# A change to a kernel

A Trainium2 kernel in raw Bass for eight cores. Each change is traced through the code before it is run; then its result is given, and at the end why.

## The inputs

From the reference program:

~~~python
D_MODEL = 1024
BATCH = 8
SEQ = 2048
DEPTH = 1
GRID_W = 64
CTX_LEN = 256
LRU_WIDTH = 1024
LRU_HEADS = 8
LRU_HEAD_DIM = LRU_WIDTH // LRU_HEADS
LRU_C = 8.0
CONV_WIDTH = 4
CONV_PAD_LEFT = 2
CONV_PAD_RIGHT = CONV_WIDTH - 1 - CONV_PAD_LEFT
FOURIER_WIDTH = 512
FOURIER_GROUPS = 4
FOURIER_GROUP_DIM = FOURIER_WIDTH // FOURIER_GROUPS
N_BRANCHES = 2
IN_COLS = 2 * LRU_WIDTH + FOURIER_WIDTH + N_BRANCHES * D_MODEL
D_FF = 4 * D_MODEL
N_MOD = 6
EPS = 1e-6
POS_MAX_PERIOD = 10000.0
def setup_inputs(seed: int = 0) -> dict:
    key = jax.random.key(seed)
    ks = jax.random.split(key, 24)
    f32 = jnp.float32
    nrm = lambda k, shape, fan_in: jax.random.normal(k, shape, f32) * (fan_in ** -0.5)
    u = jax.random.uniform(ks[12], (DEPTH, 2, LRU_WIDTH), f32, minval=0.9, maxval=0.999)
    s = u ** (1.0 / LRU_C)
    lam = jnp.log(s) - jnp.log1p(-s)
    return {
        "x": jax.random.normal(ks[0], (BATCH, SEQ, D_MODEL), f32),
        "c": jax.random.normal(ks[1], (BATCH, D_MODEL), f32),
        "ctx": jax.random.normal(ks[2], (BATCH, CTX_LEN, D_MODEL), f32),
        "c_ctx": jax.random.normal(ks[3], (D_MODEL,), f32),
        "w_mod": nrm(ks[4], (DEPTH, D_MODEL, N_MOD * D_MODEL), D_MODEL),
        "b_mod": 0.01 * jax.random.normal(ks[5], (DEPTH, N_MOD * D_MODEL), f32),
        "g_mix": 1.0 + 0.05 * jax.random.normal(ks[6], (DEPTH, D_MODEL), f32),
        "w_in": nrm(ks[7], (DEPTH, D_MODEL, IN_COLS), D_MODEL),
        "conv_w": nrm(ks[8], (DEPTH, CONV_WIDTH, LRU_WIDTH), CONV_WIDTH),
        "conv_b": 0.01 * jax.random.normal(ks[9], (DEPTH, LRU_WIDTH), f32),
        "w_a": nrm(ks[10], (DEPTH, 2, LRU_HEADS, LRU_HEAD_DIM, LRU_HEAD_DIM), LRU_HEAD_DIM),
        "b_a": 0.01 * jax.random.normal(ks[11], (DEPTH, 2, LRU_WIDTH), f32),
        "w_x": nrm(ks[13], (DEPTH, 2, LRU_HEADS, LRU_HEAD_DIM, LRU_HEAD_DIM), LRU_HEAD_DIM),
        "b_x": 0.01 * jax.random.normal(ks[14], (DEPTH, 2, LRU_WIDTH), f32),
        "lam": lam,
        "w_lru_out": nrm(ks[15], (DEPTH, LRU_WIDTH, D_MODEL), LRU_WIDTH),
        "w_f_out": nrm(ks[16], (DEPTH, FOURIER_WIDTH, D_MODEL), FOURIER_WIDTH),
        "w_out": nrm(ks[17], (DEPTH, D_MODEL, D_MODEL), D_MODEL),
        "g_mlp": 1.0 + 0.05 * jax.random.normal(ks[18], (DEPTH, D_MODEL), f32),
        "w1": nrm(ks[19], (DEPTH, D_MODEL, D_FF), D_MODEL),
        "w2": nrm(ks[20], (DEPTH, D_FF, D_MODEL), D_FF),
        "g_final": 1.0 + 0.05 * jax.random.normal(ks[21], (D_MODEL,), f32),
    }
~~~

## The kernel

This version passes the check below. Parts that the changes do not touch are left out, as marked.

~~~python
import math
import numpy as np
import ml_dtypes
from contextlib import ExitStack
import concourse.bass as bass
import concourse.mybir as mybir
from concourse.bass_utils import run_bass_kernel_spmd
F32 = mybir.dt.float32
BF16 = mybir.dt.bfloat16
AF = mybir.ActivationFunctionType
ALU = mybir.AluOpType
T = 2048
D = 1024
CT = 256
TL = CT + T
# ... lines 16 to 18 left out
GMOD1, GMOD1C, GMOD2, HGT1 = 0, 8, 16, 24
HBA, HBX, HCS, NQ, QQ, EPSC = 32, 48, 64, 80, 81, 82
V_C, V_CC, V_BM, V_GMIX, V_GMLP, V_CW, V_CB, V_BA, V_BX, V_LAM, V_GF = 0, 8, 16, 64, 72, 80, 112, 120, 136, 152, 168
XOFF = [0] + [CT + b * 512 for b in range(4)]
BLEN = [CT, 512, 512, 512, 512]
DOFF = [XOFF, [T] + [b * 512 for b in range(4)]]
BO = (2, 3, 0, 1)
MODN = (1, 3, 3, 3, 2, 2, 2, 0)
UG2 = ((0,), (1,), (2,), (3,), (4,), (5, 6), (7,), ())
FO_C = ((), (0,), (1,), (2,), (3,), (4,), (6,), ())
# ... lines 29 to 34 stand in the diff
    def din(name, shape, dt=F32):
        return nc.dram_tensor(name, shape, dt, kind="ExternalInput").ap()
    x_d = din("x", [4, 128, 8, 512])
    ctx_d = din("ctx", [128, 8, CT])
    pos_d = din("pos", [128, 384])
# ... lines 40 to 49 left out
    w1_d = din("w1", [8, 128, 4, 8, 128])
# ... lines 51 to 58 left out
    x1_d = nc.dram_tensor("x1_scr", [4, 128, 8, 512], F32, kind="Internal").ap()
    banks = [nc.alloc_psum_tensor("bank%d" % i, [128, 512], F32) for i in range(8)]
# ... lines 61 to 64 left out
    def at(name, shape, dt, off):
        n = 2 if dt == BF16 else 4
        for s in shape[1:]:
            n *= s
        assert off % 32 == 0 and off + n <= limit, "%s ends %d over" % (name, off + n - limit)
        return nc.alloc_sbuf_tensor_at(name, shape, dt, offset=off)
# ... lines 71 to 78 left out
    hv = keep("hv", [128, 96], F32)
    ones = keep("ones", [128, 128], F32)
    siluc = keep("siluc", [128, 16], BF16)
    modL = keep("modL", [128, 48], F32)
# ... lines 83 to 86 left out
    hT = keep("hT", [128, 4, 8, 512], BF16)
    R1 = cursor[0]
    R2 = R1 + 64 * KB + 128
    yt = at("yt", [128, 4, 16, 512], BF16, R1)
    xb = [at("xb0", [128, 8, 512], F32, R2 + 40 * KB), at("xb1", [128, 8, 512], F32, R2 + 56 * KB),
          at("xb2", [128, 8, 512], F32, R1), at("xb3", [128, 8, 512], F32, R1 + 16 * KB)]
    xcb = at("xcb", [128, 8, CT], F32, R2 + 72 * KB)
    wma = [at("wma%d" % b, [128, 8, 512], BF16, R1 + (32 + 8 * b) * KB) for b in range(4)]
    pos = at("pos", [128, 384], F32, R2 + 88 * KB)
    rs = [at("rs%d" % i, [128, 512], F32, R2 + (90 + 2 * i) * KB) for i in range(2)]
# ... lines 97 to 99 left out
    Z = at("Z", [128, 8, 4, 256], BF16, R1 + 32 * KB)
# ... lines 101 to 124 left out
    thr, aa = [], []
# ... lines 126 to 129 left out
    mult = [at("mult%d" % d, [128, TL], BF16, o + d * 2 * TL) for d in range(2)]
    o += 4 * TL
    thi = [at("thi%d" % d, [128, TL], BF16, o + d * 2 * TL) for d in range(2)]
# ... lines 133 to 144 left out
    umid = at("umid", [128, 4], BF16, o + 2112)
    wg1 = at("wg1_s", [128, 8, 8, 128], BF16, R2)
# ... lines 147 to 153 stand in the diff
    sq2 = [at("sq2%d" % i, [128, 512], F32, o + (2 + 2 * i) * KB) for i in range(2)]
    acc2 = at("acc2", [128, 512], F32, o + 6 * KB)
    rs2 = at("rs2", [128, 512], F32, o + 8 * KB)
    xn2 = [at("xn2%d" % i, [128, 512], F32, o + (10 + 2 * i) * KB) for i in range(2)]
    pos2 = at("pos2", [128, 384], F32, o + 14 * KB)
    w1 = at("w1_s", [128, 32, 8, 128], BF16, R1)
    hid = at("hid", [128, 32, 512], BF16, R2)
    w2 = at("w2_s", [128, 8, 32, 128], BF16, R2 + 32 * KB)
    x2a = [at("x2a%d" % b, [128, 4, 512], F32, off_h + b * 8 * KB) for b in range(4)]
    x2b = at("x2b", [128, 4, 512], F32, R2 + 96 * KB)
    sq3 = at("sq3", [128, 512], F32, off_hc)
    acc3 = at("acc3", [128, 512], F32, off_hc + 2048)
    es = ExitStack()
    def sem(name):
        return es.enter_context(nc.semaphore(name))
    d_vec, d_pos, d_id, d_four = sem("d_vec"), sem("d_pos"), sem("d_id"), sem("d_four")
    d_x = [sem("d_x%d" % i) for i in range(5)]
    d_wma = [sem("d_wma%d" % i) for i in range(4)]
    d_wf = [sem("d_wf%d" % i) for i in range(4)]
    d_tab = [sem("d_tab%d" % i) for i in range(2)]
    d_wx, d_wy, d_wgt, d_wg2, d_wfo, d_wmb = sem("d_wx"), sem("d_wy"), sem("d_wgt"), sem("d_wg2"), sem("d_wfo"), sem("d_wmb")
    d_wg1 = [sem("d_wg1%d" % i) for i in range(4)]
    d_wlru = [sem("d_wlru%d" % i) for i in range(4)]
# ... lines 177 to 191 stand in the diff
    pe_p, pe_q, pe_ny, a_p, a_ny, v_yf = sem("pe_p"), sem("pe_q"), sem("pe_ny"), sem("a_p"), sem("a_ny"), sem("v_yf")
    pe_f, v_f, a_dg = sem("pe_f"), sem("v_f"), sem("a_dg")
    pe_g, a_g, a_exp, p_sq, a_mult = sem("pe_g"), sem("a_g"), sem("a_exp"), sem("p_sq"), sem("a_mult")
    v_t1, v_bt, v_h, v_hs, p_yl = sem("v_t1"), sem("v_bt"), sem("v_h"), sem("v_hs"), sem("p_yl")
    pe_g2, a_g2, pe_fo, v_t2 = sem("pe_g2"), sem("a_g2"), sem("pe_fo"), sem("v_t2")
    pe_uy, a_uy, pe_mm, v_mm = sem("pe_uy"), sem("a_uy"), sem("pe_mm"), sem("v_mm")
# ... lines 198 to 207 stand in the diff
        ring.append((s, n))
    mods = 0
# ... lines 210 to 233 left out
    def yv(h):
        return yt[:, :, h, :]
    def sp_prog(e):
        e.dma_start(out=vecs[:], in_=vecs_d).then_inc(d_vec, 16)
        e.dma_start(out=pos[:], in_=pos_d).then_inc(d_pos, 16)
        e.dma_start(out=xb[0][:], in_=x_d[2]).then_inc(d_x[0], 16)
        e.dma_start(out=xb[1][:], in_=x_d[3]).then_inc(d_x[1], 16)
        e.wait_ge(d_wma[2], 16)
        e.dma_start(out=xb[2][:], in_=x_d[0]).then_inc(d_x[2], 16)
        e.dma_start(out=xb[3][:], in_=x_d[1]).then_inc(d_x[3], 16)
        e.dma_start(out=xcb[:], in_=ctx_d).then_inc(d_x[4], 16)
# ... lines 245 to 247 left out
        e.dma_start(out=odd[:], in_=odd_d).then_inc(d_four, 16)
        e.wait_ge(a_h, 24)
# ... lines 250 to 271 stand in the diff
                    e.wait_ge(v_fin, 8 * (b - 1) + 2 * (i + 1))
                    xx = x2a[b - 1] if i < 2 else x2b
                    j = 2 * (i % 2)
                    e.dma_start(out=out_d[b - 1][:, 2 * i:2 * i + 2, :], in_=xx[:, j:j + 2, :]).then_inc(d_out[i], 16)
# ... lines 276 to 278 left out
            e.dma_start(out=x2a[b][:], in_=x1_d[b][:, 0:4, :]).then_inc(d_x1r[0], 16)
            e.dma_start(out=x2b[:], in_=x1_d[b][:, 4:8, :]).then_inc(d_x1r[1], 16)
        for i in range(4):
            e.wait_ge(v_fin, 24 + 2 * (i + 1))
            xx = x2a[3] if i < 2 else x2b
# ... lines 284 to 287 left out
    def pe_prog(e):
        def norm_sum(n):
            w = CT if n == 4 else 512
            if n >= 2:
                e.wait_ge(a_rt, n - 1)
            for i in range(2):
                e.wait_ge(v_red, 2 * n + i + 1)
                ins = e.matmul(banks[6 + n % 2][:, 0:w], lhsT=ones[:], rhs=red[i][:, 0:w], start=i == 0, stop=i == 1)
                ins.then_inc(pe_sum, 1)
        def in_four(n):
            for g in range(4):
# ... lines 299 to 306 left out
                for k in range(8):
                    if g == 0:
                        e.wait_ge(a_h, 8 * n + k + 1)
                    ins = e.matmul(banks[i % 4][:], lhsT=wf[g][:, k, :], rhs=hT[:, BO[n], k, :], start=k == 0, stop=k == 7)
# ... lines 311 to 351 left out
        def seq_dft(n):
# ... lines 353 to 370 left out
            if kb == 1:
                e.wait_ge(a_p, n + 1)
                for i in range(8):
                    ins = e.matmul(banks[6][:, 0:1], lhsT=Z[:, i, g, 0:128], rhs=alt[:, 0:1], start=i == 0, stop=i == 7)
# ... lines 375 to 393 left out
        def gate2(dc):
            e.wait_ge(d_wg2, 16 * (dc + 1))
            for b in range(4):
                bank = bank_for("g2", 4 * dc + b)
                for k in range(8):
                    ins = e.matmul(bank[:], lhsT=wg2[:, k, :], rhs=hT[:, b, k, :], start=k == 0, stop=k == 7)
                ins.then_inc(pe_g2, 1)
        def four_out(dc, b):
# ... lines 402 to 404 left out
            for k in range(4):
                ins = e.matmul(bank[:], lhsT=wfo[:, k, :], rhs=yfT[:, k, b * 512:(b + 1) * 512], start=k == 0, stop=k == 3)
            ins.then_inc(pe_fo, 1)
        def in_y(h):
            e.wait_ge(d_wy, 16 * (h + 1))
            for b in range(4):
                bank = bank_for("uy", 4 * h + b)
                for k in range(8):
                    ins = e.matmul(bank[:], lhsT=wy[:, k, :], rhs=hT[:, b, k, :], start=k == 0, stop=k == 7)
                ins.then_inc(pe_uy, 1)
        def mod_rest(i):
            e.wait_ge(d_wmb, 16 * (i + 1))
            bank = bank_for("mod", i)
            for c in range(2):
                for k in range(8):
                    ins = e.matmul(bank[:, c:c + 1], lhsT=wmb[:, c, k, :], rhs=siluc[:, k:k + 1], start=k == 0, stop=k == 7)
            ins.then_inc(pe_mm, 1)
# ... lines 422 to 427 stand in the diff
                    e.wait_ge(a_g1, i - 1)
                elif i == 0:
                    e.wait_ge(v_f, 80)
                for k in range(8):
                    ins = e.matmul(banks[4 + i % 2][:], lhsT=wg1[:, dc, k, :], rhs=hT[:, b, k, :], start=k == 0, stop=k == 7)
                ins.then_inc(pe_g1, 1)
# ... lines 434 to 439 stand in the diff
                if b == 0 and dc % 2 == 0:
                    e.wait_ge(d_wlru[dc // 2], 16)
                if i >= 2:
                    e.wait_ge(v_tm, i - 1)
                for k in range(8):
                    ins = e.matmul(banks[i % 2][:], lhsT=wlru[:, dc, k, :], rhs=yt[:, b, k, :], start=k == 0, stop=k == 7)
                ins.then_inc(pe_l, 1)
        def out_proj(b):
            for j in range(8):
# ... lines 449 to 453 left out
                for k in range(8):
                    if j == 0:
                        e.wait_ge(v_mg, 8 * b + k + 1)
                    ins = e.matmul(banks[2 + i % 2][:], lhsT=wout[:, j, k, :], rhs=mg[:, k, :], start=k == 0, stop=k == 7)
                ins.then_inc(pe_o, 1)
        def sum2(b):
            if b == 0:
                e.wait_ge(a_uy, 32)
                e.wait_ge(v_mm, 16)
            if b >= 2:
                e.wait_ge(a_rt2, b - 1)
            e.wait_ge(v_acc2, 7 * (b + 1))
# ... lines 466 to 473 stand in the diff
                e.wait_ge(v_tm, 32)
                e.wait_ge(a_g1, 32)
# ... lines 476 to 482 stand in the diff
            if b == 0:
                e.wait_ge(d_w2[j], 16)
            if i >= 3:
                e.wait_ge(v_2, i - 2)
            elif i == 0:
                e.wait_ge(v_x1, 32)
# ... lines 489 to 495 stand in the diff
            if b == 0:
                e.wait_ge(a_rt2, 4)
            else:
                e.wait_ge(a_rt3, b)
            e.wait_ge(v_acc3, 7 * (b + 1))
            e.matmul(banks[7][:], lhsT=ones[:], rhs=acc3[:], start=True, stop=True).then_inc(pe_s3, 1)
        e.wait_ge(v_ones, 1)
        norm_sum(0)
        norm_sum(1)
        e.wait_ge(a_pre, 1)
        for b in range(4):
            e.wait_ge(d_wma[b], 16)
            for j in range(4):
                for k in range(8):
                    ins = e.matmul(banks[b][:, 2 * j:2 * j + 2], lhsT=wma[b][:, k, j * 128:(j + 1) * 128],
                                   rhs=siluc[:, k:16:8], start=k == 0, stop=k == 7)
# ... lines 512 to 524 stand in the diff
        e.wait_ge(d_four, 48)
        e.wait_ge(a_rt, 5)
# ... lines 527 to 536 left out
        for q in range(4):
            ins = e.matmul(banks[7][0:1, q * 128:(q + 1) * 128], lhsT=umid[:, q:q + 1], rhs=fcm[:, 0:128], start=True,
# ... lines 539 to 576 left out
        gate1(0)
        gate1(1)
# ... lines 579 to 593 stand in the diff
                up(b, f)
                if f == 3:
                    if b == 0:
                        sum2(3)
# ... lines 598 to 602 left out
    def act_prog(e):
        def squares(n):
            src = xcb if n == 4 else xb[n]
            w = CT if n == 4 else 512
            for i in range(2):
# ... lines 608 to 614 stand in the diff
        def root(n):
            w = CT if n == 4 else 512
# ... lines 617 to 624 stand in the diff
            for k in range(8):
                if k % 4 == 0:
                    e.wait_ge(v_xn, 2 * n + k // 4 + 1)
                if n == 4:
                    e.activation(out=hcT[:, k, :], in_=xcb[:, k, :], func=AF.Identity,
                                 scale=hv[:, GMOD1C + k:GMOD1C + k + 1], bias=modC[:, k:k + 1]).then_inc(a_h, 1)
                else:
                    e.activation(out=hT[:, BO[n], k, :], in_=xb[n][:, k, :], func=AF.Identity,
                                 scale=hv[:, GMOD1 + k:GMOD1 + k + 1], bias=modL[:, k:k + 1]).then_inc(a_h, 1)
        def mirror(n):
            for g in range(4):
# ... lines 636 to 639 left out
                e.activation(out=mir[g][:, n * 512:(n + 1) * 512], in_=banks[i % 4][:], func=AF.Identity).then_inc(a_mir, 1)
        def z_out(g):
            for j in range(0, 4, 2):
                e.wait_ge(pe_z, 4 * g + j + 1)
                e.activation(out=Z[:, 2 * j:2 * j + 2, g, :], in_=banks[6][:].rearrange("p (a b) -> p a b", a=2),
                             func=AF.Identity).then_inc(a_z, 1)
        def diag(h):
            if h > 0:
                e.wait_ge(pe_f, 10 * h)
            for k in range(4):
                e.activation(out=dg[:, k, :], in_=identf[:], func=AF.Identity,
                             scale=vecs[:, V_CW + k * 8 + h:V_CW + k * 8 + h + 1]).then_inc(a_dg, 1)
# ... lines 652 to 661 stand in the diff
                p = 10 * h + 5 * d + b
                e.wait_ge(pe_g, 2 * p + 1)
                e.activation(out=thr[d][:, do:do + n], in_=banks[2 * (p % 2)][:, 0:n], func=AF.Tanh, scale=0.5,
                             bias=hv[:, HBA + col:HBA + col + 1]).then_inc(a_g, 1)
                e.wait_ge(pe_g, 2 * p + 2)
# ... lines 667 to 680 stand in the diff
            for b in range(4):
# ... lines 682 to 685 left out
                e.activation(out=g2b[:, b, :], in_=banks[6 + place["g2", i] % 2][:], func=AF.Tanh, scale=0.5).then_inc(a_g2, 1)
# ... lines 687 to 691 left out
                             func=AF.Gelu_apprx_tanh).then_inc(a_uy, 1)
# ... lines 693 to 698 stand in the diff
                    e.wait_ge(a_mult, 16)
                e.wait_ge(pe_g1, i + 1)
                e.activation(out=g1[b % 2][:, dc, :], in_=banks[4 + i % 2][:], func=AF.Tanh, scale=0.5).then_inc(a_g1, 1)
        def squares2(b):
            for j in range(8):
                i = 8 * b + j
                e.wait_ge(v_x1, i + 1)
# ... lines 706 to 731 stand in the diff
                xx = x2a[b] if j < 4 else x2b
                e.wait_ge(v_2, i + 1)
                if j == 0:
                    if b > 0:
                        e.wait_ge(pe_s3, b)
                    e.activation(out=acc3[:], in_=xx[:, j % 4, :], func=AF.Square).then_inc(a_sq3, 1)
                else:
                    if j == 1 and b > 0:
                        e.wait_ge(v_fin, 8 * b)
                    if j > 1:
                        e.wait_ge(v_acc3, 7 * b + j - 1)
# ... lines 743 to 750 stand in the diff
        e.wait_ge(a_pre, 2)
        e.activation(out=hv[:, HCS:HCS + 16], in_=hv[:, HCS:HCS + 16], func=AF.Ln, bias=1.0).then_inc(a_pre, 1)
        e.wait_ge(v_pre, 1)
        squares(0)
        root(0)
        squares(1)
# ... lines 757 to 772 stand in the diff
        for g in range(4):
            z_out(g)
        e.wait_ge(pe_zm, 1)
        e.activation(out=zmid[:], in_=banks[7][0:1, :], func=AF.Identity).then_inc(a_zm, 1)
        diag(1)
        def p_out(n):
# ... lines 779 to 781 left out
            e.activation(out=psb[n % 2][:], in_=banks[6][:], func=AF.Identity).then_inc(a_p, 1)
# ... lines 783 to 811 left out
        gate1(0)
# ... lines 813 to 838 stand in the diff
                e.wait_ge(a_sq, 2 * n + i + 1)
                e.tensor_tensor(out=sq[:, 0:2, 0:w], in0=sq[:, 0:2, 0:w], in1=sq[:, 2:4, 0:w], op=ALU.add).then_inc(v_tree, 1)
                e.wait_ge(v_tree, 2 * n + i + 1)
                if n > 0:
                    e.wait_ge(pe_sum, 2 * (n - 1) + i + 1)
                e.tensor_tensor(out=red[i][:, 0:w], in0=sq[:, 0, 0:w], in1=sq[:, 1, 0:w], op=ALU.add).then_inc(v_red, 1)
        def normalise(n):
# ... lines 846 to 854 stand in the diff
                                op=ALU.mult).then_inc(v_xn, 1)
        def fold(n):
            b = BO[n]
            for g in range(4):
# ... lines 859 to 861 left out
                back = bass.AP(m, 1024 - 512 * b, [[1032, 128], [-1, 512]])
# ... lines 863 to 870 left out
        def x_out(h, b):
            i = 10 * h + b
            e.wait_ge(pe_f, i + 1)
            if h == 0 and b == 0:
                e.wait_ge(p_zero, 4)
            dst = uxcp[:, 2:2 + CT] if b == 4 else uxp[:, 2 + BO[b] * 512:2 + (BO[b] + 1) * 512]
            e.tensor_copy(out=dst, in_=banks[4 + i % 2][:, 0:CT if b == 4 else 512]).then_inc(v_f, 1)
        def conv_out(h, b):
# ... lines 879 to 883 left out
            ins = e.tensor_scalar(out=xc[h % 2][:, XOFF[b]:XOFF[b] + n], in0=bank[:, 0:n], scalar1=cb, scalar2=None,
                                  op0=ALU.add)
            if b == 0:
                ins = e.tensor_scalar(out=xc[h % 2][:, TL:TL + n], in0=bank[:, 0:n], scalar1=cb, scalar2=None, op0=ALU.add)
# ... lines 888 to 904 left out
        def gate_x(h, d):
            e.wait_ge(a_g, 20 * h + 10 * d + 10)
            e.wait_ge(v_f, 10 * h + 10)
            e.scalar_tensor_tensor(out=thi[d][:], in0=thi[d][:], scalar=1.0,
                                   in1=xc[h % 2][:, 0:TL] if d == 0 else xc[h % 2][:, CT:XL],
                                   op0=ALU.add, op1=ALU.mult).then_inc(v_t1, 1)
        def scale_x(h, d):
# ... lines 912 to 914 left out
            e.tensor_tensor(out=thi[d][:], in0=thi[d][:], in1=mult[d][:], op=ALU.mult).then_inc(v_bt, 1)
        def scan(h, d):
# ... lines 917 to 930 stand in the diff
            e.wait_ge(a_g2, i + 1)
            e.scalar_tensor_tensor(out=yt[:, b, 8 + dc, :], in0=g2b[:, b, :], scalar=1.0,
                                   in1=banks[6 + place["fo", i] % 2][:], op0=ALU.add, op1=ALU.mult).then_inc(v_t2, 1)
        def mod_rest(i):
            c0 = 16 + 2 * i
            e.wait_ge(pe_mm, i + 1)
            e.tensor_tensor(out=modL[:, c0:c0 + 2], in0=banks[6 + place["mod", i] % 2][:, 0:2],
                            in1=vecs[:, V_BM + c0:V_BM + c0 + 2], op=ALU.add).then_inc(v_mm, 1)
# ... lines 939 to 944 stand in the diff
                                       op1=ALU.mult).then_inc(v_tm, 1)
# ... lines 946 to 948 left out
                e.tensor_tensor(out=mg[:, dc, :], in0=tm[i % 2][:], in1=yt[:, b, 8 + dc, :], op=ALU.add).then_inc(v_mg, 1)
        def residual(b):
# ... lines 951 to 960 stand in the diff
        def add2(b, j):
            i = 7 * b + j - 1
            e.wait_ge(a_sq2, 8 * b + j + 1)
            if i > 0:
# ... lines 965 to 982 stand in the diff
            if i > 0:
                e.wait_ge(v_acc3, i)
            e.tensor_tensor(out=acc3[:], in0=acc3[:], in1=sq3[:], op=ALU.add).then_inc(v_acc3, 1)
        def residual2(b):
            for j in range(8):
                i = 8 * b + j
                xx = x2a[b] if j < 4 else x2b
# ... lines 990 to 992 left out
                e.scalar_tensor_tensor(out=xx[:, j % 4, :], in0=banks[W2B[i % 3]][:], scalar=modL[:, 40 + j:41 + j],
                                       in1=xx[:, j % 4, :], op0=ALU.mult, op1=ALU.add).then_inc(v_2, 1)
# ... lines 995 to 1003 stand in the diff
                                       in1=sq3[:], op0=ALU.mult, op1=ALU.mult).then_inc(v_fin, 1)
        e.memset(ones[:], 1.0).then_inc(v_ones, 1)
        e.memset(hv[:, NQ:NQ + 1], -0.25)
        e.memset(hv[:, QQ:QQ + 1], 0.25)
        e.memset(hv[:, EPSC:EPSC + 1], EPS)
        e.wait_ge(a_pre, 3)
        e.tensor_scalar(out=hv[:, HBA:HBA + 16], in0=vecs[:, V_BA:V_BA + 16], scalar1=0.5, scalar2=None, op0=ALU.mult)
# ... lines 1011 to 1017 stand in the diff
        for b in range(4):
            vb = V_BM + 4 * b
            e.wait_ge(pe_mod, b + 1)
            e.tensor_tensor(out=modL[:, 4 * b:4 * b + 4], in0=banks[b][:, 0:8:2], in1=vecs[:, vb:vb + 4], op=ALU.add)
            e.tensor_tensor(out=modC[:, 4 * b:4 * b + 4], in0=banks[b][:, 1:8:2], in1=vecs[:, vb:vb + 4],
                            op=ALU.add).then_inc(v_mod, 1)
        e.wait_ge(v_mod, 4)
        e.scalar_tensor_tensor(out=hv[:, GMOD1:GMOD1 + 8], in0=modL[:, 8:16], scalar=1.0, in1=vecs[:, V_GMIX:V_GMIX + 8],
# ... lines 1026 to 1041 stand in the diff
        z_out(0)
        for b in range(5):
            conv_out(0, b)
        z_out(1)
        for b in range(5):
            x_out(1, b)
# ... lines 1048 to 1095 left out
        e.scalar_tensor_tensor(out=hv[:, GMOD2:GMOD2 + 8], in0=modL[:, 32:40], scalar=1.0, in1=vecs[:, V_GMLP:V_GMLP + 8],
                               op0=ALU.add, op1=ALU.mult)
        e.tensor_scalar(out=hv[:, HGT1:HGT1 + 8], in0=modL[:, 16:24], scalar1=0.5, scalar2=None,
                        op0=ALU.mult).then_inc(v_hv2, 1)
# ... lines 1100 to 1102 left out
        norm2(0)
        merge(1)
        residual(1)
        norm2(1)
# ... lines 1107 to 1131 stand in the diff
            e.dma_start(out=wmb[:], in_=wmb_d[i]).then_inc(d_wmb, 16)
        def load_x(h):
# ... lines 1134 to 1152 left out
        def square(h, d):
            e.wait_ge(a_exp, 2 * h + d + 1)
            e.tensor_tensor(out=thr[d][:], in0=aa[d][:], in1=aa[d][:], op=ALU.mult).then_inc(p_sq, 1)
# ... lines 1156 to 1163 stand in the diff
            e.dma_start(out=wf[g][:], in_=win_d[16 + g]).then_inc(d_wf[g], 16)
        e.memset(uxp[:, 0:2], 0.0).then_inc(p_zero, 1)
        e.memset(uxp[:, T + 2:T + 4], 0.0).then_inc(p_zero, 1)
        e.memset(uxcp[:, 0:2], 0.0).then_inc(p_zero, 1)
# ... lines 1168 to 1177 stand in the diff
        load_x(2)
        e.wait_ge(pe_sum, 10)
        load_mod(0)
        for h in range(8):
# ... lines 1182 to 1219 left out
            if h == 7:
                e.wait_ge(v_h, 15)
# ... lines 1222 to 1225 left out
                load_y(h + 1)
            y_lru(h)
# ... lines 1228 to 1247 stand in the diff
    with es:
        block = es.enter_context(nc.Block())
# ... lines 1250 to 1300 left out
    w_lru_out, w_f_out, w_out, g_mlp, w1, w2, g_final = f(w_lru_out)[0], f(w_f_out)[0], f(w_out)[0], f(g_mlp)[0], f(w1)[0], f(w2)[0], f(g_final)
# ... lines 1302 to 1319 left out
    shared["w1"] = _groups(w1, 4)
# ... lines 1321 to 1341 left out
~~~

## The check

Each version is built for the chip and then run in the instruction-level simulator with its race detector on. The run must end, and the outputs must be finite and agree with the reference within bounds. A version can fail by a data race, a semaphore race, a deadlock, NaN or inf, wrong values, a read of memory that it has not written, or a refusal by the build. The simulator fills memory that was never written with NaN and refuses most reads of bytes that still belong to an earlier tile. The race detector takes semaphore waits and drains, with what follows from them, as order. Queue order serves between TensorE's matmuls and transposes, except in the row-tile case below; on another engine it does not order a compute instruction's write after an earlier compute instruction's read, whatever the distance. It also counts as data races, when nothing orders them, two engines on one PSUM bank and 32-partition quadrant, reads included; two matmuls from different row tiles of one tiling mode into one bank and quadrant; and two Pool instructions in which different Q7 cores both read or both write the same 16 partitions, the cores being counted from each operand's start partition. A wait on an engine's compute instruction covers its earlier compute instructions. Most reads of SBUF or PSUM bytes last written under another tensor's name are refused, padding included.

## Change 1, to the kernel above

~~~diff
--- before.py
+++ after.py
@@ -29,6 +29,7 @@
 FO_D = ((), (), (), (), (), (5,), (7,), ())
 W1B = (0, 1, 4, 5)
 W2B = (2, 3, 6)
+FORD = tuple(range(8)) + tuple(range(16, 32)) + tuple(range(8, 16))
 KB = 1024
 def build_program():
     nc = bass.Bass("TRN2", target_bir_lowering=False)
@@ -147,7 +148,10 @@
     wlru = at("wlru_s", [128, 8, 8, 128], BF16, R2 + 16 * KB)
     g1 = [at("g1%d" % i, [128, 8, 512], BF16, R2 + (32 + 8 * i) * KB) for i in range(2)]
     wout = at("wout_s", [128, 8, 8, 128], BF16, R2 + 48 * KB)
-    xp = at("xp", [128, 8, 512], F32, R2 + 64 * KB)
+    xp0 = at("xp0", [128, 8, 512], F32, R2 + 64 * KB)
+    xp1 = at("xp1", [128, 8, 512], F32, R1)
+    xp3 = at("xp3", [128, 8, 512], F32, R1 + 16 * KB)
+    xp = [xp0, xp1, xp0, xp3]
     mg = at("mg", [128, 8, 512], BF16, R2 + 80 * KB)
     o = R2 + 88 * KB
     tm = [at("tm%d" % i, [128, 512], BF16, o + 1024 * i) for i in range(2)]
@@ -177,15 +181,15 @@
     d_wout = [sem("d_wout%d" % i) for i in range(2)]
     d_w1 = [sem("d_w1%d" % i) for i in range(8)]
     d_w2 = [sem("d_w2%d" % i) for i in range(8)]
-    d_xp = [sem("d_xp%d" % i) for i in range(2)]
-    d_x1s = [sem("d_x1s%d" % i) for i in range(2)]
+    d_xp = [sem("d_xp%d" % i) for i in range(4)]
+    d_x1s = [sem("d_x1s%d" % i) for i in range(4)]
     d_x1r = [sem("d_x1r%d" % i) for i in range(2)]
     d_out = [sem("d_out%d" % i) for i in range(4)]
     d_pos2 = sem("d_pos2")
     a_pre, v_pre, v_ones, p_zero = sem("a_pre"), sem("v_pre"), sem("v_ones"), sem("p_zero")
     pe_mod, v_mod, v_hv = sem("pe_mod"), sem("v_mod"), sem("v_hv")
-    p_add, a_sq, v_tree, v_red, pe_sum, a_rt, v_rs, v_xn, a_h = (
-        sem("p_add"), sem("a_sq"), sem("v_tree"), sem("v_red"), sem("pe_sum"), sem("a_rt"), sem("v_rs"), sem("v_xn"),
+    v_add, a_sq, v_tree, v_red, pe_sum, a_rt, a_rs, v_xn, a_h = (
+        sem("v_add"), sem("a_sq"), sem("v_tree"), sem("v_red"), sem("pe_sum"), sem("a_rt"), sem("a_rs"), sem("v_xn"),
         sem("a_h"))
     pe_u, a_mir, v_fold, v_umid = sem("pe_u"), sem("a_mir"), sem("v_fold"), sem("v_umid")
     pe_z, a_z, v_z, pe_zm, a_zm = sem("pe_z"), sem("a_z"), sem("v_z"), sem("pe_zm"), sem("a_zm")
@@ -198,10 +202,10 @@
     v_hv2 = sem("v_hv2")
     pe_g1, a_g1, pe_l, v_tm, v_mg = sem("pe_g1"), sem("a_g1"), sem("pe_l"), sem("v_tm"), sem("v_mg")
     p_xp, pe_o, v_x1, a_sq2, v_acc2 = sem("p_xp"), sem("pe_o"), sem("v_x1"), sem("a_sq2"), sem("v_acc2")
-    pe_s2, a_rt2, v_rs2, v_xn2, a_h2 = sem("pe_s2"), sem("a_rt2"), sem("v_rs2"), sem("v_xn2"), sem("a_h2")
+    pe_s2, a_rt2, a_rs2, v_xn2, a_h2 = sem("pe_s2"), sem("a_rt2"), sem("a_rs2"), sem("v_xn2"), sem("a_h2")
     pe_1, a_1, v_1 = sem("pe_1"), sem("a_1"), sem("v_1")
     pe_2, v_2, a_sq3, v_acc3 = sem("pe_2"), sem("v_2"), sem("a_sq3"), sem("v_acc3")
-    pe_s3, a_rt3, v_rs3, v_fin = sem("pe_s3"), sem("a_rt3"), sem("v_rs3"), sem("v_fin")
+    pe_s3, a_rt3, a_rs3, v_fin = sem("pe_s3"), sem("a_rt3"), sem("a_rs3"), sem("v_fin")
     ring, place = [], {}
     def piece(kind, i, s, n):
         place[kind, i] = len(ring)
@@ -250,22 +254,30 @@
         e.dma_start(out=ctab[:], in_=ct_d.rearrange("a p k n -> p a k n")).then_inc(d_tab[0], 16)
         e.wait_ge(a_h, 32)
         e.dma_start(out=stab[:], in_=st_d.rearrange("a p k n -> p a k n")).then_inc(d_tab[1], 16)
+        def save(b):
+            for i in range(2):
+                e.wait_ge(v_x1, 8 * b + 4 * (i + 1))
+                e.dma_start(out=x1_d[b][:, 4 * i:4 * i + 4, :], in_=xp[b][:, 4 * i:4 * i + 4, :]).then_inc(d_x1s[b], 16)
         for b in range(4):
             if b == 0:
                 e.wait_ge(p_yl, 8)
                 e.dma_start(out=pos2[:], in_=pos_d).then_inc(d_pos2, 16)
             for i in range(2):
-                if b > 0:
-                    e.wait_ge(v_xn2, 8 * (b - 1) + 4 * (i + 1))
-                    e.wait_ge(d_x1s[i], 16 * b)
-                e.dma_start(out=xp[:, 4 * i:4 * i + 4, :], in_=x_d[b][:, 4 * i:4 * i + 4, :]).then_inc(d_xp[i], 16)
-            for i in range(2):
-                e.wait_ge(v_x1, 8 * b + 4 * (i + 1))
-                e.dma_start(out=x1_d[b][:, 4 * i:4 * i + 4, :], in_=xp[:, 4 * i:4 * i + 4, :]).then_inc(d_x1s[i], 16)
+                if b == 1:
+                    e.wait_ge(v_mg, 8)
+                if b == 2:
+                    e.wait_ge(v_xn2, 4 * (i + 1))
+                    e.wait_ge(d_x1s[0], 32)
+                if b == 3:
+                    e.wait_ge(v_mg, 16)
+                e.dma_start(out=xp[b][:, 4 * i:4 * i + 4, :], in_=x_d[b][:, 4 * i:4 * i + 4, :]).then_inc(d_xp[b], 16)
+            if b > 0:
+                save(b - 1)
+        save(3)
         for b in range(4):
             if b == 0:
-                for i in range(2):
-                    e.wait_ge(d_x1s[i], 64)
+                for i in range(4):
+                    e.wait_ge(d_x1s[i], 32)
                 e.wait_ge(a_h2, 32)
             else:
                 for i in range(4):
@@ -422,6 +434,8 @@
         def gate1(b):
             for dc in range(8):
                 i = 8 * b + dc
+                if b >= 2 and dc == 2:
+                    sum2(b - 2)
                 if b == 0 and dc % 2 == 0:
                     e.wait_ge(d_wg1[dc // 2], 16)
                 if i >= 2:
@@ -434,6 +448,8 @@
         def lru_out(b):
             for dc in range(8):
                 i = 8 * b + dc
+                if b == 3 and dc == 2:
+                    sum2(2)
                 if b == 0 and dc == 0:
                     e.wait_ge(p_yl, 8)
                     e.wait_ge(a_g, 160)
@@ -466,8 +482,9 @@
             e.matmul(banks[6 + b % 2][:], lhsT=ones[:], rhs=acc2[:], start=True, stop=True).then_inc(pe_s2, 1)
         def up(b, f):
             i = 32 * b + f
-            if b == 0 and f % 4 == 0:
-                e.wait_ge(d_w1[f // 4], 16)
+            ff = FORD[f] if b == 0 else f
+            if b == 0 and ff % 4 == 0:
+                e.wait_ge(d_w1[ff // 4], 16)
             if i >= 4:
                 e.wait_ge(a_1, i - 3)
             elif i == 0:
@@ -476,7 +493,7 @@
             for k in range(8):
                 if f == 0:
                     e.wait_ge(a_h2, 8 * b + k + 1)
-                ins = e.matmul(banks[W1B[i % 4]][:], lhsT=w1[:, f, k, :], rhs=hT[:, b, k, :], start=k == 0, stop=k == 7)
+                ins = e.matmul(banks[W1B[i % 4]][:], lhsT=w1[:, ff, k, :], rhs=hT[:, b, k, :], start=k == 0, stop=k == 7)
             ins.then_inc(pe_1, 1)
         def down(b, j):
             i = 8 * b + j
@@ -489,7 +506,7 @@
                 e.wait_ge(a_rt2, 3)
             for f in range(32):
                 if j == 0:
-                    e.wait_ge(v_1, 32 * b + f + 1)
+                    e.wait_ge(v_1, 32 * b + (FORD.index(f) if b == 0 else f) + 1)
                 ins = e.matmul(banks[W2B[i % 3]][:], lhsT=w2[:, j, f, :], rhs=hid[:, f, :], start=f == 0, stop=f == 31)
             ins.then_inc(pe_2, 1)
         def sum3(b):
@@ -512,13 +529,13 @@
             ins.then_inc(pe_mod, 1)
         in_four(0)
         in_x(0, 0)
+        norm_sum(2)
         in_four(1)
         in_x(0, 1)
-        norm_sum(2)
         norm_sum(3)
+        norm_sum(4)
         in_four(2)
         in_x(0, 2)
-        norm_sum(4)
         in_four(3)
         in_x(0, 3)
         in_x(0, 4)
@@ -579,15 +596,12 @@
         lru_out(0)
         out_proj(0)
         gate1(2)
-        sum2(0)
         lru_out(1)
         out_proj(1)
         gate1(3)
-        sum2(1)
         lru_out(2)
         out_proj(2)
         lru_out(3)
-        sum2(2)
         out_proj(3)
         for b in range(4):
             for f in range(32):
@@ -608,7 +622,7 @@
                 if n == 4:
                     e.wait_ge(d_x[4], 16)
                 else:
-                    e.wait_ge(p_add, 2 * n + i + 1)
+                    e.wait_ge(v_add, 2 * n + i + 1)
                 if 2 * n + i > 0:
                     e.wait_ge(v_red, 2 * n + i)
                 e.activation(out=sq[:, :, 0:w], in_=src[:, 4 * i:4 * i + 4, :], func=AF.Square).then_inc(a_sq, 1)
@@ -617,8 +631,10 @@
             e.wait_ge(pe_sum, 2 * n + 2)
             if n >= 2:
                 e.wait_ge(v_xn, 2 * (n - 1))
-            e.activation(out=rs[n % 2][:, 0:w], in_=banks[6 + n % 2][:, 0:w], func=AF.Sqrt, scale=1.0 / D,
+            e.activation(out=rs[n % 2][:, 0:w], in_=banks[6 + n % 2][:, 0:w], func=AF.Ln, scale=1.0 / D,
                          bias=hv[:, EPSC:EPSC + 1]).then_inc(a_rt, 1)
+            e.wait_ge(a_rt, n + 1)
+            e.activation(out=rs[n % 2][:, 0:w], in_=rs[n % 2][:, 0:w], func=AF.Exp, scale=-0.5).then_inc(a_rs, 1)
         def modulate(n):
             if n == 0:
                 e.wait_ge(v_hv, 2)
@@ -652,10 +668,7 @@
         def gates(h, d):
             col = d * 8 + h
             if h > 0:
-                if d == 0:
-                    e.wait_ge(v_hs, h)
-                else:
-                    e.wait_ge(p_yl, h)
+                e.wait_ge(v_h, 2 * (h - 1) + d + 1)
             for b in range(5):
                 n = BLEN[b]
                 do = DOFF[d][b]
@@ -667,14 +680,15 @@
                 e.activation(out=thi[d][:, do:do + n], in_=banks[2 * (p % 2) + 1][:, 0:n], func=AF.Tanh, scale=0.5,
                              bias=hv[:, HBX + col:HBX + col + 1]).then_inc(a_g, 1)
             e.wait_ge(a_g, 20 * h + 10 * d + 10)
-            if h > 0:
-                e.wait_ge(v_h, 2 * (h - 1) + d + 1)
             e.activation(out=aa[d][:], in_=thr[d][:], func=AF.Exp, scale=hv[:, HCS + col:HCS + col + 1],
                          bias=hv[:, HCS + col:HCS + col + 1]).then_inc(a_exp, 1)
         def root_gate(h, d):
             e.wait_ge(p_sq, 2 * h + d + 1)
             if h > 0:
-                e.wait_ge(v_bt, 2 * (h - 1) + d + 1)
+                if d == 0:
+                    e.wait_ge(v_hs, h)
+                else:
+                    e.wait_ge(p_yl, h)
             e.activation(out=mult[d][:], in_=thr[d][:], func=AF.Sqrt, scale=hv[:, NQ:NQ + 1],
                          bias=hv[:, QQ:QQ + 1]).then_inc(a_mult, 1)
         def gate2(dc):
@@ -693,6 +707,10 @@
         def gate1(b):
             for dc in range(8):
                 i = 8 * b + dc
+                if b >= 2 and dc == 2:
+                    norm2(b - 2)
+                if b >= 2 and dc >= 2:
+                    modulate2(b - 2, dc - 2)
                 if b >= 2:
                     e.wait_ge(v_tm, 8 * (b - 2) + dc + 1)
                 elif b == 1 and dc == 0:
@@ -706,26 +724,29 @@
                 if j == 0:
                     if b > 0:
                         e.wait_ge(pe_s2, b)
-                    e.activation(out=acc2[:], in_=xp[:, j, :], func=AF.Square).then_inc(a_sq2, 1)
+                    e.activation(out=acc2[:], in_=xp[b][:, j, :], func=AF.Square).then_inc(a_sq2, 1)
                 else:
                     if 7 * b + j - 1 >= 2:
                         e.wait_ge(v_acc2, 7 * b + j - 2)
-                    e.activation(out=sq2[j % 2][:], in_=xp[:, j, :], func=AF.Square).then_inc(a_sq2, 1)
+                    e.activation(out=sq2[j % 2][:], in_=xp[b][:, j, :], func=AF.Square).then_inc(a_sq2, 1)
         def norm2(b):
             e.wait_ge(pe_s2, b + 1)
             if b > 0:
                 e.wait_ge(v_xn2, 8 * b)
-            e.activation(out=rs2[:], in_=banks[6 + b % 2][:], func=AF.Sqrt, scale=1.0 / D,
+            e.activation(out=rs2[:], in_=banks[6 + b % 2][:], func=AF.Ln, scale=1.0 / D,
                          bias=hv[:, EPSC:EPSC + 1]).then_inc(a_rt2, 1)
+            e.wait_ge(a_rt2, b + 1)
+            e.activation(out=rs2[:], in_=rs2[:], func=AF.Exp, scale=-0.5).then_inc(a_rs2, 1)
             e.wait_ge(v_hv2, 1)
-            for k in range(8):
-                e.wait_ge(v_xn2, 8 * b + k + 1)
-                e.activation(out=hT[:, b, k, :], in_=xn2[k % 2][:], func=AF.Identity, scale=hv[:, GMOD2 + k:GMOD2 + k + 1],
-                             bias=modL[:, 24 + k:25 + k]).then_inc(a_h2, 1)
+        def modulate2(b, k):
+            e.wait_ge(v_xn2, 8 * b + k + 1)
+            e.activation(out=hT[:, b, k, :], in_=xn2[k % 2][:], func=AF.Identity, scale=hv[:, GMOD2 + k:GMOD2 + k + 1],
+                         bias=modL[:, 24 + k:25 + k]).then_inc(a_h2, 1)
         def relu(b, f):
             i = 32 * b + f
             e.wait_ge(pe_1, i + 1)
-            e.activation(out=hid[:, f, :], in_=banks[W1B[i % 4]][:], func=AF.Relu).then_inc(a_1, 1)
+            ff = FORD[f] if b == 0 else f
+            e.activation(out=hid[:, ff, :], in_=banks[W1B[i % 4]][:], func=AF.Relu).then_inc(a_1, 1)
         def squares3(b):
             for j in range(8):
                 i = 8 * b + j
@@ -743,8 +764,10 @@
                     e.activation(out=sq3[:], in_=xx[:, j % 4, :], func=AF.Square).then_inc(a_sq3, 1)
         def root3(b):
             e.wait_ge(pe_s3, b + 1)
-            e.activation(out=sq3[:], in_=banks[7][:], func=AF.Sqrt, scale=1.0 / D,
+            e.activation(out=sq3[:], in_=banks[7][:], func=AF.Ln, scale=1.0 / D,
                          bias=hv[:, EPSC:EPSC + 1]).then_inc(a_rt3, 1)
+            e.wait_ge(a_rt3, b + 1)
+            e.activation(out=sq3[:], in_=sq3[:], func=AF.Exp, scale=-0.5).then_inc(a_rs3, 1)
         e.wait_ge(d_vec, 16)
         e.activation(out=siluc[:], in_=vecs[:, 0:16], func=AF.Silu).then_inc(a_pre, 1)
         e.activation(out=hv[:, HCS:HCS + 16], in_=vecs[:, V_LAM:V_LAM + 16], func=AF.Exp, scale=-1.0).then_inc(a_pre, 1)
@@ -757,16 +780,16 @@
         root(1)
         modulate(0)
         modulate(1)
+        squares(2)
         mirror(0)
-        squares(2)
+        root(2)
         mirror(1)
-        root(2)
         squares(3)
+        modulate(2)
+        squares(4)
         root(3)
-        modulate(2)
+        root(4)
         modulate(3)
-        squares(4)
-        root(4)
         modulate(4)
         e.wait_ge(d_id, 16)
         diag(0)
@@ -813,26 +836,40 @@
         gate1(1)
         squares2(0)
         gate1(2)
-        norm2(0)
+        modulate2(0, 6)
+        modulate2(0, 7)
         squares2(1)
         gate1(3)
-        norm2(1)
+        modulate2(1, 6)
+        modulate2(1, 7)
         squares2(2)
         norm2(2)
+        for k in range(8):
+            modulate2(2, k)
         squares2(3)
         for b in range(4):
             for f in range(32):
                 relu(b, f)
-                if f == 5:
-                    if b == 0:
-                        norm2(3)
-                    else:
-                        root3(b - 1)
+                if b == 0 and f == 5:
+                    norm2(3)
+                if b == 0 and 6 <= f < 14:
+                    modulate2(3, f - 6)
+                if b > 0 and f == 5:
+                    root3(b - 1)
             squares3(b)
         root3(3)
     def rev(t):
         return bass.AP(t, TL - 1, [[TL, 128], [-1, TL]])
     def vec_prog(e):
+        def add_pos(n):
+            b = BO[n]
+            e.wait_ge(d_pos, 16)
+            e.wait_ge(d_x[n], 16)
+            rows = bass.AP(pos, 8 * b, [[384, 128], [32, 4], [1, 8], [0, 64]])
+            cols = bass.AP(pos, 128, [[384, 128], [64, 4], [0, 8], [1, 64]])
+            for i in range(2):
+                v = xb[n][:, 4 * i:4 * i + 4, :].rearrange("p k (r c) -> p k r c", r=8)
+                e.tensor_tensor(out=v, in0=v, in1=rows if i == 0 else cols, op=ALU.add).then_inc(v_add, 1)
         def reduce(n):
             w = CT if n == 4 else 512
             for i in range(2):
@@ -846,9 +883,9 @@
             w = CT if n == 4 else 512
             r = rs[n % 2]
             xx = xcb if n == 4 else xb[n]
-            e.wait_ge(a_rt, n + 1)
-            e.reciprocal(out=r[:, 0:w], in_=r[:, 0:w]).then_inc(v_rs, 1)
-            e.wait_ge(v_rs, n + 1)
+            e.wait_ge(a_rs, n + 1)
+            if n < 4:
+                e.wait_ge(v_add, 2 * n + 2)
             rb = bass.AP(r, 0, [[512, 128], [0, 4], [1, w]])
             for i in range(2):
                 e.tensor_tensor(out=xx[:, 4 * i:4 * i + 4, :], in0=xx[:, 4 * i:4 * i + 4, :], in1=rb,
@@ -917,14 +954,14 @@
             n = 2 * h + d
             e.wait_ge(v_bt, n + 1)
             if d == 0:
-                e.tensor_tensor_scan(out=thi[0][:], data0=aa[0][:], data1=thi[0][:], initial=0.0, op0=ALU.mult,
+                e.tensor_tensor_scan(out=mult[0][:], data0=aa[0][:], data1=thi[0][:], initial=0.0, op0=ALU.mult,
                                      op1=ALU.add).then_inc(v_h, 1)
             else:
-                e.tensor_tensor_scan(out=rev(thi[1]), data0=rev(aa[1]), data1=rev(thi[1]), initial=0.0, op0=ALU.mult,
+                e.tensor_tensor_scan(out=rev(mult[1]), data0=rev(aa[1]), data1=rev(thi[1]), initial=0.0, op0=ALU.mult,
                                      op1=ALU.add).then_inc(v_h, 1)
         def both(h):
             e.wait_ge(v_h, 2 * h + 2)
-            e.tensor_tensor(out=thi[1][:, 0:T], in0=thi[0][:, CT:TL], in1=thi[1][:, 0:T], op=ALU.add).then_inc(v_hs, 1)
+            e.tensor_tensor(out=mult[1][:, 0:T], in0=mult[0][:, CT:TL], in1=mult[1][:, 0:T], op=ALU.add).then_inc(v_hs, 1)
         def four_out(dc, b):
             i = 4 * dc + b
             e.wait_ge(pe_fo, i + 1)
@@ -939,6 +976,8 @@
         def merge(b):
             for dc in range(8):
                 i = 8 * b + dc
+                if b == 3 and dc >= 3:
+                    normalise2(2, dc - 3)
                 e.wait_ge(a_g1, i + 1)
                 e.wait_ge(pe_l, i + 1)
                 e.scalar_tensor_tensor(out=tm[i % 2][:], in0=g1[b % 2][:, dc, :], scalar=1.0, in1=banks[i % 2][:], op0=ALU.add,
@@ -951,10 +990,9 @@
             for j in range(8):
                 i = 8 * b + j
                 e.wait_ge(pe_o, i + 1)
-                if j % 4 == 0:
-                    e.wait_ge(p_xp, 2 * b + j // 4 + 1)
-                e.scalar_tensor_tensor(out=xp[:, j, :], in0=banks[2 + i % 2][:], scalar=hv[:, HGT1 + j:HGT1 + j + 1],
-                                       in1=xp[:, j, :], op0=ALU.mult, op1=ALU.add).then_inc(v_x1, 1)
+                e.wait_ge(p_xp, i + 1)
+                e.scalar_tensor_tensor(out=xp[b][:, j, :], in0=banks[2 + i % 2][:], scalar=hv[:, HGT1 + j:HGT1 + j + 1],
+                                       in1=xp[b][:, j, :], op0=ALU.mult, op1=ALU.add).then_inc(v_x1, 1)
                 if j >= 2:
                     add2(b, j - 1)
             add2(b, 7)
@@ -965,18 +1003,20 @@
                 e.wait_ge(v_acc2, i)
             e.tensor_tensor(out=acc2[:], in0=acc2[:], in1=sq2[j % 2][:], op=ALU.add).then_inc(v_acc2, 1)
         def norm2(b):
-            e.wait_ge(a_rt2, b + 1)
-            e.reciprocal(out=rs2[:], in_=rs2[:]).then_inc(v_rs2, 1)
-            e.wait_ge(v_rs2, b + 1)
             for k in range(8):
-                i = 8 * b + k
-                if i >= 2:
-                    e.wait_ge(a_h2, i - 1)
-                e.tensor_tensor(out=xn2[k % 2][:], in0=xp[:, k, :], in1=rs2[:], op=ALU.mult).then_inc(v_xn2, 1)
+                normalise2(b, k)
+        def normalise2(b, k):
+            i = 8 * b + k
+            if k == 0:
+                e.wait_ge(a_rs2, b + 1)
+            if i >= 2:
+                e.wait_ge(a_h2, i - 1)
+            e.tensor_tensor(out=xn2[k % 2][:], in0=xp[b][:, k, :], in1=rs2[:], op=ALU.mult).then_inc(v_xn2, 1)
         def square_up(b, f):
             i = 32 * b + f
             e.wait_ge(a_1, i + 1)
-            e.tensor_tensor(out=hid[:, f, :], in0=hid[:, f, :], in1=hid[:, f, :], op=ALU.mult).then_inc(v_1, 1)
+            ff = FORD[f] if b == 0 else f
+            e.tensor_tensor(out=hid[:, ff, :], in0=hid[:, ff, :], in1=hid[:, ff, :], op=ALU.mult).then_inc(v_1, 1)
         def add3(b, j):
             i = 7 * b + j - 1
             e.wait_ge(a_sq3, 8 * b + j + 1)
@@ -995,9 +1035,7 @@
                 if j > 0:
                     add3(b, j)
         def final(b):
-            e.wait_ge(a_rt3, b + 1)
-            e.reciprocal(out=sq3[:], in_=sq3[:]).then_inc(v_rs3, 1)
-            e.wait_ge(v_rs3, b + 1)
+            e.wait_ge(a_rs3, b + 1)
             for j in range(8):
                 xx = x2a[b] if j < 4 else x2b
                 e.scalar_tensor_tensor(out=xx[:, j % 4, :], in0=xx[:, j % 4, :], scalar=vecs[:, V_GF + j:V_GF + j + 1],
@@ -1011,7 +1049,9 @@
         e.tensor_scalar(out=hv[:, HBX:HBX + 16], in0=vecs[:, V_BX:V_BX + 16], scalar1=0.5, scalar2=None, op0=ALU.mult)
         e.tensor_scalar(out=hv[:, HCS:HCS + 16], in0=hv[:, HCS:HCS + 16], scalar1=-4.0, scalar2=None,
                         op0=ALU.mult).then_inc(v_pre, 1)
+        add_pos(0)
         reduce(0)
+        add_pos(1)
         normalise(0)
         reduce(1)
         normalise(1)
@@ -1026,16 +1066,18 @@
                                op0=ALU.add, op1=ALU.mult).then_inc(v_hv, 1)
         e.scalar_tensor_tensor(out=hv[:, GMOD1C:GMOD1C + 8], in0=modC[:, 8:16], scalar=1.0,
                                in1=vecs[:, V_GMIX:V_GMIX + 8], op0=ALU.add, op1=ALU.mult).then_inc(v_hv, 1)
+        add_pos(2)
         reduce(2)
         x_out(0, 0)
+        add_pos(3)
         normalise(2)
+        x_out(0, 1)
         reduce(3)
-        x_out(0, 1)
+        reduce(4)
         normalise(3)
-        reduce(4)
         fold(2)
+        normalise(4)
         x_out(0, 2)
-        normalise(4)
         fold(3)
         x_out(0, 3)
         x_out(0, 4)
@@ -1107,25 +1149,27 @@
         merge(2)
         residual(2)
         merge(3)
-        norm2(2)
+        for k in range(5, 8):
+            normalise2(2, k)
         residual(3)
         for b in range(4):
             for f in range(32):
                 square_up(b, f)
-                if f == 5:
-                    if b == 0:
-                        norm2(3)
-                    else:
-                        final(b - 1)
+                if b == 0 and 5 <= f < 13:
+                    normalise2(3, f - 5)
+                if b > 0 and f == 5:
+                    final(b - 1)
             residual2(b)
         final(3)
     def pool_prog(e):
-        def add_pos(xx, b, s, p):
-            rows = bass.AP(p, 8 * b, [[384, 128], [32, 4], [1, 8], [0, 64]])
-            cols = bass.AP(p, 128, [[384, 128], [64, 4], [0, 8], [1, 64]])
-            for i in range(2):
-                v = xx[:, 4 * i:4 * i + 4, :].rearrange("p k (r c) -> p k r c", r=8)
-                e.tensor_tensor(out=v, in0=v, in1=rows if i == 0 else cols, op=ALU.add).then_inc(s, 1)
+        def add_pos(xx, b):
+            for k in range(8):
+                if k < 4:
+                    p = bass.AP(pos2, 32 * k + 8 * b, [[384, 128], [1, 8], [0, 64]])
+                else:
+                    p = bass.AP(pos2, 128 + 64 * (k - 4), [[384, 128], [0, 8], [1, 64]])
+                v = xx[:, k, :].rearrange("p (r c) -> p r c", r=8)
+                e.tensor_tensor(out=v, in0=v, in1=p, op=ALU.add).then_inc(p_xp, 1)
         def load_mod(i):
             if i > 0:
                 e.wait_ge(pe_mm, i)
@@ -1156,8 +1200,9 @@
         def y_lru(h):
             e.wait_ge(v_hs, h + 1)
             e.wait_ge(a_uy, 4 * h + 4)
-            e.tensor_tensor(out=yv(h), in0=thi[1][:, 0:T].rearrange("p (b t) -> p b t", b=4), in1=yv(h),
+            e.tensor_tensor(out=yv(h), in0=mult[1][:, 0:T].rearrange("p (b t) -> p b t", b=4), in1=yv(h),
                             op=ALU.mult).then_inc(p_yl, 1)
+        e.wait_ge(d_x[0], 16)
         for b in range(4):
             e.dma_start(out=wma[b][:], in_=wma_d[b]).then_inc(d_wma[b], 16)
         for g in range(4):
@@ -1168,10 +1213,6 @@
         e.memset(uxcp[:, CT + 2:CT + 4], 0.0).then_inc(p_zero, 1)
         load_x(0)
         load_gates(0)
-        e.wait_ge(d_pos, 16)
-        for n in range(4):
-            e.wait_ge(d_x[n], 16)
-            add_pos(xb[n], BO[n], p_add, pos)
         load_fo(0)
         load_g2(0)
         load_x(1)
@@ -1228,20 +1269,28 @@
             if mods_before(h + 1, 0) < 16:
                 load_mod(mods_before(h + 1, 0))
         e.wait_ge(d_pos2, 16)
-        for b in range(4):
-            e.wait_ge(d_xp[0], 16 * (b + 1))
-            e.wait_ge(d_xp[1], 16 * (b + 1))
-            add_pos(xp, b, p_xp, pos2)
-            e.wait_ge(v_mg, 8 * (b + 1))
+        def load_up(b):
             for i in range(2):
                 e.dma_start(out=w1[:, 8 * b + 4 * i:8 * b + 4 * i + 4, :, :], in_=w1_d[2 * b + i]).then_inc(d_w1[2 * b + i], 16)
+        for b in range(4):
+            e.wait_ge(d_xp[b], 32)
+            add_pos(xp[b], b)
+            if b == 3:
+                e.wait_ge(d_x1s[1], 32)
+                e.wait_ge(v_xn2, 16)
+                load_up(0)
+                e.wait_ge(v_mg, 24)
+                load_up(2)
+        e.wait_ge(v_mg, 32)
+        load_up(3)
         for j in range(8):
             if j == 2:
                 e.wait_ge(pe_o, 32)
             if j == 4:
                 e.wait_ge(v_xn2, 32)
-                e.wait_ge(d_x1s[0], 64)
-                e.wait_ge(d_x1s[1], 64)
+                e.wait_ge(d_x1s[2], 32)
+                e.wait_ge(d_x1s[3], 32)
+                load_up(1)
             if j == 7:
                 e.wait_ge(a_h2, 32)
             e.dma_start(out=w2[:, j, :, :], in_=w2_d[j]).then_inc(d_w2[j], 16)
~~~

### Trace

1. Hunks, in diff order.
- `FORD` reorders block 0 of the MLP: 0..7, 16..31, 8..15.
- `xp` becomes `xp0` (R2+64K, batches 0 and 2), `xp1` (R1) and `xp3` (R1+16K). `d_xp` and `d_x1s` become one per batch.
- `p_add` becomes `v_add`; the reciprocal semaphores become `a_rs`, `a_rs2`, `a_rs3`.
- SP: new load/save order. PE: `sum2` moves inside `gate1`/`lru_out`; `up`/`down` use `FORD`; `norm_sum` moves.
- ACT: Sqrt becomes Ln then Exp(-0.5); `gates`/`root_gate` waits change; `modulate2` is split out and interleaved.
- Vector: `add_pos` for the opening phase, `scan` writes `mult`, `normalise2` interleaved. Pool: per-k `add_pos`, `load_up` order, `y_lru` reads `mult[1]`.

2. New buffers. `yt` spans R1..R1+64K, 16 KB per batch, so `xp1` is exactly `yt[0]` and `xp3` exactly `yt[1]`. SP waits `v_mg` 8 and 16. `v_mg` 8 follows merge(0), which reads `yt[0, 8+dc]` and waits `pe_l`, so the matmul reads of `yt[0]` are done too. `xp0` reloads for batch 2 after `v_xn2` 4 and 8 and `d_x1s[0]` 32. The ACT squares of batch 0 sit upstream of `v_xn2` through `v_acc2`, `pe_s2`, `a_rs2`. No reader is left over.

3. `w1` overlays. Each f takes 2 KB: f 0..7 is `xp1`, 8..15 is `xp3`, 16..23 is `yt[2]`, 24..31 is `yt[3]`. `load_up(0)` waits `d_x1s[1]` 32 and `v_xn2` 16; `load_up(2)` waits `v_mg` 24; `load_up(3)` waits `v_mg` 32; `load_up(1)` waits `v_xn2` 32 and `d_x1s[3]` 32. Each matches its region. Both DMAs of a pair feed one semaphore, but the wait is for the full 32, which needs both DMAs' full 16; the Trainium skill says that only the full 16 means all data landed.

4. Does late `load_up(1)` deadlock with block 0? It needs `v_xn2` 32, made by `normalise2(3,7)` at `square_up` f=12. That waits `a_h2` 30, from `modulate2(3,5)` at relu f=11. `up` first needs ff=8 at f=24. `norm2(3)` at f=5 needs `sum2(3)`, issued after f=3. The w2 transfers before it need only `v_mg` 32 and `pe_o` 32. The cycle does not exist.

5. `FORD` consistency. `up` reads `w1[:, ff]`, waiting `d_w1[ff // 4]` when ff%4 is 0; the order keeps aligned groups of four. `relu` and `square_up` use the same ff. `down` waits `FORD.index(f) + 1`: f=8 waits `v_1` 25, f=31 waits 24, f=0 waits 1. Sums are complete.

6. `w2` regions. j=4,5 cover `xp0`: `d_x1s[2]` 32 and `v_xn2` 32 precede. j=0,1 cover `g1`: `v_mg` 32. j=7 covers `tm`, `sq2`, `acc2`: `a_h2` 32. These hold.

7. Interleaving of `gate1(2)`. PE does dc 0 and 1, then `sum2(0)`, which waits `v_acc2` 7; ACT has finished `squares2(0)` before its `gate1(2)`. ACT at dc=2 runs `norm2(0)`, then `modulate2(0,0)`, which needs `v_xn2` 1 from Vector `norm2(0)`. `normalise2(0,7)` waits `a_h2` 6, given by `modulate2(0,5)` at dc=7. Meanwhile ACT's `v_tm` waits are on merge(0), already done. The third batch behaves alike: `gate1(3)` needs `v_tm` from merge(1), earlier on Vector.

8. `lru_out(3)` at dc=2 runs `sum2(2)`. Merge(3) reaches dc=2 only after `pe_l` 27, which PE issues after `sum2(2)`; then `normalise2(2,0)` waits `a_rs2` 3, and ACT goes from `squares2(2)` straight to `norm2(2)` and `modulate2`. `normalise2(2,2)` waits `a_h2` 17. The last three come before residual(3). It advances. Bank 6 is rewritten by `sum2(2)` only after `a_rt2` 1; `down` takes bank 6 after `a_rt2` 3.

9. Opening phase. Vector: add_pos(0), reduce(0), add_pos(1), normalise(0). ACT `squares(n)` waits `v_add`, `normalise` waits `v_add` 2n+2. ACT squares(2) precedes mirror(0), so `norm_sum(2)` on PE before in_four(1) gets `v_red` 6. reduce(4) needs squares(4), which follows modulate(2), needing `v_xn` 6 from normalise(2), earlier on Vector. `norm_sum(4)` waits `a_rt` 3, so bank 6 has been read. root(4) waits `v_xn` 6 for its rs slot. root(3) comes before normalise(3). No stall on the printed lines.

10. `pos` is now read by Vector. Could a table load overwrite it? SP's `ctab` load waits `a_h` 24, implying `v_xn` 6, and add_pos(3) stands before normalise(2) on Vector. The reads are covered.

11. Ln/Exp chain. In-place Exp waits `a_rt` n+1, `a_rt2` b+1, `a_rt3` b+1, so the write-read is ordered. exp(-0.5·ln(v+eps)) equals the reciprocal root; the Trainium skill measures exp at up to 165 ULP, far below bf16 rounding.

12. LRU change. `scan` reads `thi`, `aa` and writes `mult`; `scale_x` read `mult` before, ordered by `v_bt`. `gates(h,d)` now waits `v_h` 2(h-1)+d+1: `thr`, `thi`, `aa` are then free, root_gate's own read of `thr` preceding through `scale_x`. `root_gate` waits `v_hs` h (d=0: `both` has read `mult[0]`) or `p_yl` h (d=1: `y_lru` has read `mult[1]`). These waits are the old ones moved later, so no new cycle appears.

13. After h=7, does anything overwrite `mult` while `both(7)` or `y_lru(7)` still uses it? `xp0` is safe: SP waits `p_yl` 8. `gate1` on ACT waits only `a_mult` 16 for `g1[1]`, and Pool has a load after `v_h` 15. The offset of `mult` and those Pool loads are left out, so this stays unseen; the verdict cannot rest on it.

14. Operands. Vector `add_pos` has three free dims per operand, and Pool's per-k form has two, all SBUF. `p_xp` rises by 8 per batch, and `residual` waits i+1. Two Pool instructions always start at partition 0, so cores agree.

15. Weighing. No printed line gives a fault. The riskiest access is the scan into `mult`, closed between heads by `v_hs` and `p_yl` in `root_gate`; the unseen end-of-loop overlays are the residual risk, and would show as a data race. The forecast is a pass.

Verdict before the run: it passes the check (chance of passing: 75 in 100).

### Result

The version passed the check.

## Why change 1 passed

A near version failed with a semaphore race:

~~~text
SemaphoreRace: SP (I-167) increments semaphore 151:d_xp0 from 16 to 32 and is not ordered after Pool (I-9312)'s wait for it >= 16, which can be met by SP (I-164) (incremented it to 16) and also by this update: on hardware the wait may pass after either.
~~~

From that version to this one:

~~~diff
--- before.py
+++ after.py
@@ -182,6 +182,6 @@
     d_w1 = [sem("d_w1%d" % i) for i in range(8)]
     d_w2 = [sem("d_w2%d" % i) for i in range(8)]
-    d_xp = [sem("d_xp%d" % i) for i in range(2)]
-    d_x1s = [sem("d_x1s%d" % i) for i in range(2)]
+    d_xp = [sem("d_xp%d" % i) for i in range(4)]
+    d_x1s = [sem("d_x1s%d" % i) for i in range(4)]
     d_x1r = [sem("d_x1r%d" % i) for i in range(2)]
     d_out = [sem("d_out%d" % i) for i in range(4)]
@@ -258,5 +258,5 @@
             for i in range(2):
                 e.wait_ge(v_x1, 8 * b + 4 * (i + 1))
-                e.dma_start(out=x1_d[b][:, 4 * i:4 * i + 4, :], in_=xp[b][:, 4 * i:4 * i + 4, :]).then_inc(d_x1s[i], 16)
+                e.dma_start(out=x1_d[b][:, 4 * i:4 * i + 4, :], in_=xp[b][:, 4 * i:4 * i + 4, :]).then_inc(d_x1s[b], 16)
         for b in range(4):
             if b == 0:
@@ -268,8 +268,8 @@
                 if b == 2:
                     e.wait_ge(v_xn2, 4 * (i + 1))
-                    e.wait_ge(d_x1s[i], 16)
+                    e.wait_ge(d_x1s[0], 32)
                 if b == 3:
                     e.wait_ge(v_mg, 16)
-                e.dma_start(out=xp[b][:, 4 * i:4 * i + 4, :], in_=x_d[b][:, 4 * i:4 * i + 4, :]).then_inc(d_xp[i], 16)
+                e.dma_start(out=xp[b][:, 4 * i:4 * i + 4, :], in_=x_d[b][:, 4 * i:4 * i + 4, :]).then_inc(d_xp[b], 16)
             if b > 0:
                 save(b - 1)
@@ -277,6 +277,6 @@
         for b in range(4):
             if b == 0:
-                for i in range(2):
-                    e.wait_ge(d_x1s[i], 64)
+                for i in range(4):
+                    e.wait_ge(d_x1s[i], 32)
                 e.wait_ge(a_h2, 32)
             else:
@@ -1274,9 +1274,7 @@
                 e.dma_start(out=w1[:, 8 * b + 4 * i:8 * b + 4 * i + 4, :, :], in_=w1_d[2 * b + i]).then_inc(d_w1[2 * b + i], 16)
         for b in range(4):
-            e.wait_ge(d_xp[0], 16 * (b + 1))
-            e.wait_ge(d_xp[1], 16 * (b + 1))
+            e.wait_ge(d_xp[b], 32)
             add_pos(xp[b], b)
             if b == 3:
-                e.wait_ge(d_x1s[0], 32)
                 e.wait_ge(d_x1s[1], 32)
                 e.wait_ge(v_xn2, 16)
@@ -1291,6 +1289,6 @@
             if j == 4:
                 e.wait_ge(v_xn2, 32)
-                e.wait_ge(d_x1s[0], 64)
-                e.wait_ge(d_x1s[1], 64)
+                e.wait_ge(d_x1s[2], 32)
+                e.wait_ge(d_x1s[3], 32)
                 load_up(1)
             if j == 7:
~~~

The weak place is batch 1's load. SP issues it after `e.wait_ge(v_mg, 8)`, and `merge(0)` raises `v_mg` to 8 before `residual(0)` waits on `p_xp`. So nothing orders that load after Pool's wait for batch 0, or after the completion of batch 0's load.

In the near version both batches incremented `d_xp[i]`, and Pool waited `d_xp[0] >= 16 * (b + 1)`. The message reports this: SP I-167 takes `d_xp0` from 16 to 32 unordered after Pool I-9312's wait for 16, which I-164 also meets. Likely I-164 is batch 0's first half and I-167 batch 1's.

Here `d_xp[b]` receives only batch b's two DMAs, 16 each, and Pool waits for 32. Both are needed and no later load touches it.

The kernel before the change also shared `d_xp[i]`, but its reload waited `v_xn2`, downstream of `p_xp` and so of Pool's wait.

The deciding rule is behind the message: a later increment must be ordered after a wait it can meet, or after the increments that the wait counts. The Trainium skill's page on DMA gives the hardware side: two DMAs in flight on one semaphore can fill a count before the earlier has fully landed, so each slot needs its own. Harm on a chip from the near version: not run.

The trace in hindsight. The forecast was right. Steps 2 to 9 carried the pass, but no step asked whether a later load could meet an earlier `d_xp` wait; step 3 only noted that "the wait is for the full 32". Step 7, "The third batch behaves alike": `gate1(3)` is the fourth gate batch and carries `norm2(1)`. Step 12, "These waits are the old ones moved later", is false: `v_hs` and `p_yl` moved later, but `v_h` moved ahead of the Tanh loop, and the `v_bt` wait went, covered by `v_h` and then `v_hs` or `p_yl`. Steps 12 and 13 rested on left-out lines of `scale_x` and on unseen overlays; the pass settles the end-of-loop doubt for the simulator.

To carry over. When a buffer reload is given an earlier trigger, check that the new trigger still follows the consumer's wait on the old load's semaphore, or the increments which that wait counts; otherwise give each load its own semaphore, with the wait at its full total.
